# A change to a kernel

A Trainium2 kernel in raw Bass. Each change is traced through the code before it is run; then its result is given, and at the end why.

## The inputs

From the reference program:

~~~python
D_MODEL = 1024
BATCH = 1
SEQ = 1024
DEPTH = 1
N_META = 16
BLK = 128
WINDOW = 128
ROPE_THETA = 10000.0
EPS = 1e-6
NEG_INF = -1e30
SWA_HQ = 8
SWA_HKV = 2
SWA_G = SWA_HQ // SWA_HKV
SWA_DH = 64
DIFF_H = 8
DIFF_DQ = 32
DIFF_DV = 2 * DIFF_DQ
IN_WIDTHS = (SWA_HQ * SWA_DH, SWA_HKV * SWA_DH, SWA_HKV * SWA_DH,
             DIFF_H * 2 * DIFF_DQ, DIFF_H * 2 * DIFF_DQ, DIFF_H * DIFF_DV)
IN_WIDTH = 2304
MIX_WIDTH = SWA_HQ * SWA_DH + DIFF_H * DIFF_DV
N_EXPERTS = 32
TOP_K = 4
D_FF = D_MODEL
SWIGLU_LIMIT = 7.0
SWIGLU_ALPHA = 1.702
MOE_BLK = 128
kernel_name = "hymba_swa_sink_diffattn_gptoss_moe"
_drawn_inputs = setup_inputs
def setup_inputs(seed: int = 0) -> dict:
    key = jax.random.key(seed)
    ks = jax.random.split(key, 24)
    f32 = jnp.float32
    def nrm(k, shape, s):
        return jax.random.normal(k, shape, f32) * s
    def gain(k, shape):
        return 1.0 + 0.05 * jax.random.normal(k, shape, f32)
    return {
        "x": nrm(ks[0], (BATCH, SEQ, D_MODEL), 1.0),
        "meta_tokens": nrm(ks[1], (N_META, D_MODEL), 1.0),
        "g_attn": gain(ks[2], (DEPTH, D_MODEL)),
        "w_in": nrm(ks[3], (DEPTH, D_MODEL, IN_WIDTH), D_MODEL ** -0.5),
        "g_q_swa": gain(ks[4], (DEPTH, SWA_DH)),
        "g_k_swa": gain(ks[5], (DEPTH, SWA_DH)),
        "g_q_diff": gain(ks[6], (DEPTH, DIFF_DQ)),
        "g_k_diff": gain(ks[7], (DEPTH, DIFF_DQ)),
        "sink_swa": nrm(ks[8], (DEPTH, SWA_HQ), 0.5),
        "lambda_q1": nrm(ks[9], (DEPTH, DIFF_DQ), 0.1),
        "lambda_k1": nrm(ks[10], (DEPTH, DIFF_DQ), 0.1),
        "lambda_q2": nrm(ks[11], (DEPTH, DIFF_DQ), 0.1),
        "lambda_k2": nrm(ks[12], (DEPTH, DIFF_DQ), 0.1),
        "g_diff_head": gain(ks[13], (DEPTH, DIFF_DV)),
        "w_out": nrm(ks[14], (DEPTH, MIX_WIDTH, D_MODEL), MIX_WIDTH ** -0.5),
        "g_ffn": gain(ks[15], (DEPTH, D_MODEL)),
        "w_router": nrm(ks[16], (DEPTH, D_MODEL, N_EXPERTS), D_MODEL ** -0.5),
        "b_router": nrm(ks[17], (DEPTH, N_EXPERTS), 0.01),
        "w_mlp1": nrm(ks[18], (DEPTH, N_EXPERTS, D_MODEL, 2 * D_FF), D_MODEL ** -0.5),
        "b_mlp1": nrm(ks[19], (DEPTH, N_EXPERTS, 2 * D_FF), 0.02),
        "w_mlp2": nrm(ks[20], (DEPTH, N_EXPERTS, D_FF, D_MODEL), D_FF ** -0.5),
        "b_mlp2": nrm(ks[21], (DEPTH, N_EXPERTS, D_MODEL), 0.02),
    }
def setup_inputs(seed=0):
    import zlib
    import numpy as np
    out = dict(_drawn_inputs(seed))
    spreads = {}
    factors = {'g_q_swa': 5.522,
     'g_k_swa': 3.717,
     'sink_swa': 8.0,
     'lambda_q2': 3.492,
     'b_mlp1': 5.73,
     'b_mlp2': 6.584}
    for name, (base, spread) in spreads.items():
        noise = np.random.default_rng([zlib.crc32(name.encode()), seed]).standard_normal(out[name].shape)
        drawn = base * np.exp(spread * noise) if base else spread * noise
        out[name] = __import__('jax').numpy.asarray(drawn.astype(out[name].dtype))
    for name, factor in factors.items():
        out[name] = (out[name] * factor).astype(out[name].dtype)
    return out
~~~

## The kernel

This version passes the check below. Parts that the changes do not touch are left out, as marked.

~~~python
import math
from contextlib import ExitStack
import numpy as np
import concourse.bass as bass
from concourse import mybir
F32 = mybir.dt.float32
F32R = mybir.dt.float32r
I32 = mybir.dt.int32
U32 = mybir.dt.uint32
ALU = mybir.AluOpType
ACT = mybir.ActivationFunctionType
AX = mybir.AxisListType
P = 128
D = 1024
KC = D // P
SEQ = 1024
NT = SEQ // P
N_META = 16
KEYS = SEQ + N_META
EPS = 1e-6
EPS_HEAD = 1e-5
HQ, HKV, DH = 8, 2, 64
G = HQ // HKV
HD, DQ, DV = 8, 32, 64
LAMBDA_INIT = 0.8 - 0.6 * math.exp(0.0)
QA, KA, VA, QD, KD, VD, IN_W = 0, 512, 640, 768, 1280, 1792, 2304
R_KA, R_QD, R_KD, R_W = 512, 640, 1152, 1664
RC = R_W // P
N_EXP, TOP_K = 32, 4
LIMIT, ALPHA = 7.0, 1.702
GLU_LIMIT = LIMIT / (1.0 + math.exp(-ALPHA * LIMIT))
CAP = SEQ
JOB = 2 * P
FEW = P // 2
MAX_JOBS = N_EXP + SEQ * TOP_K // JOB - 1
# ... lines 36 to 38 left out
    n = [0]
    def step(ins):
        n[0] += 1
        ins.then_inc(sem, 1)
        eng.wait_ge(sem, n[0])
    return step
def release(nc, semaphores):
    nc.clear_and_free_semaphores(semaphores)
    nc.all_engine_barrier()
def project(nc, a, v_all, qk_dram):
    with ExitStack() as ctx:
        sb = lambda n, s, d=F32: ctx.enter_context(nc.sbuf_tensor(n, s, d))
        used = []
# ... lines 52 to 86 stand in the diff
                                                        sem("t2_done"), sem("rotated"))
# ... lines 88 to 116 stand in the diff
        def _(sp):
            def load_x(t):
                if t >= 2:
# ... lines 120 to 387 stand in the diff
    def __init__(self, nc, ctx):
        sb = lambda n, s, d=F32: ctx.enter_context(nc.sbuf_tensor(n, s, d))
        self.nc = nc
        self.w_sb = sb("w_out_sb", [P, KC, D])
        self.wr = sb("w_router_sb", [P, KC, N_EXP])
        self.br = sb("b_router_sb", [P, N_EXP])
        self.gd = sb("g_head_sb", [P, DV])
        self.gf = sb("g_ffn_sb", [P, D])
        self.cst = sb("cst", [P, C_W])
        self.ones = sb("ones", [P, P])
        self.landed = ctx.enter_context(nc.semaphore("route_landed"))
    def load(self, sp, a):
        landed = self.landed
        sp.dma_start(self.cst[:, :], a["consts"][:, :]).then_inc(landed, 16)
        sp.dma_start(self.gd[:, :], a["g_diff_head"][0, :].partition_broadcast(P)).then_inc(landed, 16)
        for c in range(2):
            sp.dma_start(self.w_sb[:, 4 * c:4 * c + 4, :],
                         a["w_out"][0, 512 * c:512 * c + 512, :].rearrange("(k p) n -> p k n", p=P)).then_inc(landed, 16)
        sp.dma_start(self.gf[:, :], a["g_ffn"][0, :].partition_broadcast(P)).then_inc(landed, 16)
        sp.dma_start(self.br[:, :], a["b_router"][0, :].partition_broadcast(P)).then_inc(landed, 16)
        with self.nc.allow_non_contiguous_dma("128 byte rows, once"):
            sp.dma_start(self.wr[:, :, :], a["w_router"][0].rearrange("(k p) n -> p k n", p=P)).then_inc(landed, 16)
        sp.dma_start(self.ones[:, :], a["ones"][:, :]).then_inc(landed, 16)
class DiffStacks:
    def __init__(self, nc, ctx):
        sb = lambda n, s, d=F32: ctx.enter_context(nc.sbuf_tensor(n, s, d))
        sem = lambda n: ctx.enter_context(nc.semaphore(n))
        self.q_st = sb("q_st", [P, 2, 2, SEQ], F32R)
        self.k_st = sb("k_st", [P, 2, 2, KEYS], F32R)
        self.ident = sb("ident2", [P, P])
        self.lam = sb("lam", [P, 4, DQ])
        self.const_landed = sem("const_landed2")
        self.st_sem = [sem(f"stack_landed{i}") for i in range(2)]
    def load_small(self, sp, a):
        sp.dma_start(self.ident[:, :], a["consts"][:, 0:P]).then_inc(self.const_landed, 16)
        for i, n in enumerate(("lambda_q1", "lambda_k1", "lambda_q2", "lambda_k2")):
            sp.dma_start(self.lam[:, i, :], a[n][0, :].partition_broadcast(P)).then_inc(self.const_landed, 16)
    def load_head(self, sp, qk_dram, h):
        for j in range(4):
            rows = slice(32 * j, 32 * j + 32)
            for buf, at, part, n in ((self.q_st, R_QD, j % 2, SEQ), (self.k_st, R_KD, j // 2, KEYS)):
                src = qk_dram[part, at + h * 64:at + h * 64 + 64, 0:n].rearrange("(s d) n -> d s n", s=2)
                sp.dma_start(buf[rows, h % 2, :, 0:n].bitcast(F32), src).then_inc(self.st_sem[h % 2], 16)
def attend_diff(nc, a, v_all, mixed, qk_dram, stacks, weights):
    with ExitStack() as ctx:
        sb = lambda n, s, d=F32: ctx.enter_context(nc.sbuf_tensor(n, s, d))
        sem = lambda n: ctx.enter_context(nc.semaphore(n))
        ps = lambda n, s: ctx.enter_context(nc.psum_tensor(n, s, F32))
        q_st, k_st, ident, lam = stacks.q_st, stacks.k_st, stacks.ident, stacks.lam
        const_landed, st_sem = stacks.const_landed, stacks.st_sem
        e = sb("e", [P, 2, 2, KEYS])
        dsb = sb("dsb", [P, 2, KEYS])
# ... lines 440 to 442 left out
        meta_s = sb("meta_s", [P, 2, 2 * NT, N_META])
# ... lines 444 to 454 left out
        S = lambda i: s_ps[i][:, :, :].rearrange("p b n -> p (b n)")
# ... lines 456 to 464 left out
        U = HD * NT
        NG = U // 4
        STEPS = U + 8
        block = ctx.enter_context(nc.Block())
        copied_in = lambda n: (n - 9) // 4 if n >= 9 and (n - 9) % 4 == 0 and (n - 9) // 4 < NG else None
        back_in = lambda n: copied_in(n - 1)
        order = [("scores", 0)]
        for n in range(STEPS):
            if 2 <= n <= U + 1:
                order.append(("meta", n - 2))
# ... lines 475 to 480 left out
        def _(sp):
# ... lines 482 to 486 left out
        def _(act):
# ... lines 488 to 495 left out
            for n in range(STEPS):
                for i in range(2):
                    if n < U:
# ... lines 499 to 503 left out
                        act.activation(e[:, n % 2, i, 0:SEQ], S(i), ACT.Exp, bias=nm[:, k:k + 1],
                                       accum_out=ls[:, n % 2, 0, i:i + 1]).then_inc(s_used, 1)
                        act.activation(e[:, n % 2, i, SEQ:KEYS], meta_s[:, (n // NT) % 2, 2 * (n % NT) + i, :], ACT.Exp,
                                       bias=nm[:, k:k + 1], accum_out=ls[:, n % 2, 1, i:i + 1]).then_inc(exp_done, 1)
# ... lines 508 to 511 left out
                if g is not None:
# ... lines 513 to 515 left out
                    act.copy(ot[:, :], o_ps[0:DV, :]).then_inc(ot_done, 1)
        @block.vector
        def _(dve):
            step = chained(dve, dve_chain)
            dve.wait_ge(const_landed, 16 * 5)
            for i in range(2):
                dve.tensor_tensor_reduce(lam[:, 2 * i, :], lam[:, 2 * i, :], lam[:, 2 * i + 1, :], 1.0, 0.0,
                                         ALU.mult, ALU.add, lw[:, i:i + 1]).then_inc(lam_dots, 1)
# ... lines 524 to 534 left out
            def maximum(n, i):
# ... lines 536 to 545 left out
                at = 2 * (n % NT) + i
# ... lines 547 to 593 left out
        def _(pool):
# ... lines 595 to 607 left out
        def _(pe):
# ... lines 609 to 679 left out
def attend_window(nc, a, v_all, mixed, qk_dram, stacks):
    with ExitStack() as ctx:
        sb = lambda n, s, d=F32: ctx.enter_context(nc.sbuf_tensor(n, s, d))
        sem = lambda n: ctx.enter_context(nc.semaphore(n))
# ... lines 684 to 692 left out
        ident = sb("ident3", [P, P])
# ... lines 694 to 696 left out
        xs = sb("xsink", [P, 2, G])
# ... lines 698 to 712 left out
        U = NT * HKV
        bands = [[t + d for d in (-1, 0, 1) if 0 <= t + d < NT] for t in range(NT)]
        which = [0 if t == 0 else 2 if t == NT - 1 else 1 for t in range(NT)]
        nchunk = [len(bands[u // HKV]) + 1 for u in range(U)]
        before = [sum(nchunk[:u]) for u in range(U + 1)]
# ... lines 718 to 720 left out
        def _(sp):
            def load_piece(i):
                (q0, q1), cols = pieces[i]
                for part in range(2):
                    rows = slice(64 * part, 64 * part + 64)
                    src = qk_dram[part, 0:HQ * DH, q0:q1].rearrange("(h d) n -> d h n", d=DH)
                    sp.dma_start(q_st[rows, :, q0:q1].bitcast(F32), src).then_inc(piece_landed[i], 16)
                    for twice in range(2):
                        for k0, k1 in cols:
                            src = qk_dram[part, R_KA:R_KA + HKV * DH, k0:k1].rearrange("(h d) n -> d h n", d=DH)
                            dst = k_st[64 * twice:64 * twice + 64, part, :, k0:k1]
# ... lines 732 to 743 left out
        def _(pe):
            pe.wait_ge(landed, 16 * 3)
            def scores(u):
# ... lines 747 to 750 left out
                k0, nb = bands[t][0] * P, (nchunk[u] - 1) * P
# ... lines 752 to 869 left out
        sb = lambda n, s, d=F32: ctx.enter_context(nc.sbuf_tensor(n, s, d))
        sem = lambda n: ctx.enter_context(nc.semaphore(n))
        ps = lambda n, s: ctx.enter_context(nc.psum_tensor(n, s, F32))
        w_sb, wr, br, gd, gf = weights.w_sb, weights.wr, weights.br, weights.gd, weights.gf
        cst, ones, landed = weights.cst, weights.ones, weights.landed
        xs = sb("xs4", [P, 2, D])
        hsq = sb("hsq", [P, HD * DV])
        hs = sb("hs4", [P, HD])
        hr = sb("hr4", [P, HD])
# ... lines 879 to 882 left out
        ss = sb("ss4", [P, NT])
        rs = sb("rs4", [P, NT])
        eps = sb("eps4", [P, 2])
# ... lines 886 to 894 left out
        dst = sb("dst", [P, NT, TOP_K])
# ... lines 896 to 909 left out
        hs_done, hstd_done, head_done = sem("hs4_done"), sem("hstd4_done"), sem("head_done")
        tm_ready, mt_a, mt_v = sem("tm_ready"), sem("mt_act"), sem("mt_dve")
        o_ready, h2_done = sem("o4_ready"), sem("h2_done")
        ss_done, std_done, v_done = sem("ss4_done"), sem("std4_done"), sem("v_done")
# ... lines 914 to 923 left out
            def load_x(t):
                if t >= 2:
                    sp.wait_ge(h2_done, 2 * (t - 1))
                sp.dma_start(xs[:, t % 2, :], a["x"][0, t * P:(t + 1) * P, :]).then_inc(x_sem[t % 2], 16)
# ... lines 928 to 960 left out
            def head_std(t):
                act.wait_ge(hs_done, t + 1)
                act.activation(hr[:, :], hs[:, :], ACT.Sqrt, bias=eps[:, 1:2], scale=1.0 / DV).then_inc(hstd_done, 1)
# ... lines 964 to 1003 left out
            def heads(t):
                m = mixed[:, t, 512:1024]
                v = m.rearrange("p (h d) -> p h d", d=DV)
                step(dve.tensor_tensor(hsq[:, :], m, m, ALU.mult))
                if t >= 1:
                    dve.wait_ge(head_done, t)
                dve.tensor_reduce(hs[:, :], hsq[:, :].rearrange("p (h d) -> p h d", d=DV), AX.X, ALU.add).then_inc(hs_done, 1)
                dve.wait_ge(hstd_done, t + 1)
                step(dve.reciprocal(hr[:, :], hr[:, :]))
                step(dve.tensor_tensor(v, v, hr[:, :].unsqueeze(2).broadcast_to((P, HD, DV)), ALU.mult))
                dve.tensor_tensor(v, v, gd[:, :].unsqueeze(1).broadcast_to((P, HD, DV)), ALU.mult).then_inc(head_done, 1)
# ... lines 1015 to 1027 left out
            def normalise(t):
                dve.wait_ge(std_done, t + 1)
                step(dve.reciprocal(rs[:, t:t + 1], rs[:, t:t + 1]))
                dve.scalar_tensor_tensor(out=vs[:, t % 2, :], in0=h2[:, t % 2, :], scalar=rs[:, t:t + 1], in1=gf[:, :],
                                         op0=ALU.mult, op1=ALU.mult).then_inc(v_done, 1)
# ... lines 1033 to 1176 left out
def experts(nc, a, jobs, onehot, v_dram, slot_dram, y_dram):
    with ExitStack() as ctx:
        sb = lambda n, s, d=F32: ctx.enter_context(nc.sbuf_tensor(n, s, d))
        sem = lambda n: ctx.enter_context(nc.semaphore(n))
        ps = lambda n, s: ctx.enter_context(nc.psum_tensor(n, s, F32))
        NP = 12
        RAW, SPL, AHEAD = 6, 4, 3
        PK = KC // 2
        raw = sb("raw", [P, RAW, PK * 512])
        whi = sb("whi", [P, SPL, PK * 512], F32R)
        wlo = sb("wlo", [P, SPL, PK * 512], F32R)
# ... lines 1188 to 1194 left out
        low = sb("low_rows", [FEW, 512])
# ... lines 1196 to 1204 left out
        ident = sb("ident5", [P, P])
# ... lines 1206 to 1208 left out
        G, LIN = 0, 1
        w_landed = [sem(f"w_landed{i}") for i in range(RAW)]
        const_landed, setup = sem("const_landed5"), sem("setup5")
        hi_done, lo_done, w_used = sem("hi_split"), sem("lo_split"), sem("w_used")
# ... lines 1213 to 1584 left out
            def product(bank, xh, xl, half, kc, s, at, few, start, stop):
                hi, lo = whi[:, s, at:at + 512], wlo[:, s, at:at + 512]
                if few and half:
                    ins = pe.matmul(bank, xh[:, 1, kc, :], hi, start=start, stop=stop, skip_group_check=True)
                    ins = pe.matmul(bank[0:FEW], xh[:, 1, kc, 0:FEW], lo, start=False, stop=stop, skip_group_check=True)
                    return ins
                pe.matmul(bank, xh[:, half, kc, :], hi, start=start, stop=False, skip_group_check=True)
                pe.matmul(bank, xh[:, half, kc, :], lo, start=False, stop=False, skip_group_check=True)
                return pe.matmul(bank, xl[:, half, kc, :], hi, start=False, stop=stop, skip_group_check=True)
# ... lines 1594 to 1689 left out
        sb = lambda n, s, d=F32: ctx.enter_context(nc.sbuf_tensor(n, s, d))
        sem = lambda n: ctx.enter_context(nc.semaphore(n))
# ... lines 1692 to 1724 left out
def build(nc, a, out):
    dram = lambda n, s, d=F32: nc.dram_tensor(n, s, d, kind="Internal").ap()
    qk_dram = dram("qk_dram", [2, R_W, KEYS])
# ... lines 1728 to 1730 left out
    with nc.sbuf_tensor("gates", [P, NT, TOP_K], F32) as gates, nc.sbuf_tensor("jobs", [1, 4, NJ], I32) as jobs, \
            nc.sbuf_tensor("onehot", [P, NJ], F32) as onehot:
        with nc.sbuf_tensor("v_all", [P, NT + 1, 640], F32) as v_all:
# ... lines 1734 to 1744 left out
    cols = []
# ... lines 1746 to 1784 left out
~~~

## The check

Each version is built for the chip and then run in the instruction-level simulator with its race detector on. The run must end, and the outputs must be finite and agree with the reference within bounds. A version can fail by a data race, a semaphore race, a deadlock, NaN or inf, wrong values, a read of memory that it has not written, or a refusal by the build. The simulator fills memory that was never written with NaN and refuses most reads of bytes that still belong to an earlier tile.

## Change 1, to the kernel above

~~~diff
--- before.py
+++ after.py
@@ -52,35 +52,53 @@
         def sem(n):
             used.append(nc.alloc_semaphore(n + "_in"))
             return used[-1]
-        w_sb = sb("w_in_sb", [P, KC, IN_W])
+        T = NT + 1
+        RAW, RING, GW = 4, 14, 512
+        LATE = 2 * KC - RING
+        groups = [(VD, VD + 512, None, 0, 0), (QD, QD + 512, R_QD, DQ, 0), (KD, KD + 512, R_KD, DQ, 1),
+                  (QA, QA + 512, 0, DH, 0), (KA, KA + 256, R_KA, DH, 1)]
+        NG = len(groups)
+        rows = [P] * NT + [N_META]
+        items = [(g, t) for g in range(NG) for t in range(T) if t < NT or groups[g][0] not in (QD, QA)]
+        NI = len(items)
+        first_of = [items.index((g, 0)) for g in range(NG)]
+        last_of = [max(i for i in range(NI) if items[i][0] == g) for g in range(NG)]
+        FH = first_of[1]
+        NP = NG * KC
+        raw = sb("w_in_raw", [P, RAW, GW])
+        whi = sb("w_in_hi", [P, RING, GW], F32R)
+        wlo = sb("w_in_lo", [P, RING, GW], F32R)
         xs = sb("xs", [P, 2, D])
-        us = sb("us", [P, 2, D])
-        ut = sb("ut", [P, 2, KC, P])
+        us = sb("us", [P, D])
+        ut_hi = sb("ut_hi", [P, KC, KEYS], F32R)
+        ut_lo = sb("ut_lo", [P, KC, KEYS], F32R)
         g_sb = sb("g_attn_sb", [P, D])
         rope = sb("rope_sb", [P, NT + 1, 96])
         gains = sb("gains_sb", [P, 2, DH])
         gaind = sb("gaind_sb", [P, 2, DQ])
         ident = sb("ident1", [P, P])
-        pr = sb("pr", [P, 2, IN_W])
-        qn = sb("qn", [P, R_W])
-        t1 = sb("t1", [P, R_W])
-        t2 = sb("t2", [P, R_W])
-        ro = sb("ro", [P, 2, R_W])
-        hi = sb("qk_hi", [P, 2, RC, P], F32R)
-        lo = sb("qk_lo", [P, 2, RC, P], F32R)
-        ss = sb("ss1", [P, NT + 1])
-        rs = sb("rs1", [P, NT + 1])
-        hs = sb("hs", [P, 42])
-        hr = sb("hr", [P, 42])
+        pr = sb("pr", [P, 2, GW])
+        sq = sb("sq", [P, GW])
+        qn = sb("qn", [P, 2, GW])
+        t1 = sb("t1", [P, GW])
+        t2 = sb("t2", [P, GW])
+        ro = sb("ro", [P, 2, GW])
+        hi = sb("qk_hi", [P, 2, 4, P], F32R)
+        lo = sb("qk_lo", [P, 2, 4, P], F32R)
+        ss = sb("ss1", [P, T])
+        rs = sb("rs1", [P, T])
+        hs = sb("hs", [P, 16])
+        hr = sb("hr", [P, 16])
         eps = sb("eps1", [P, 1])
         ptu = ctx.enter_context(nc.psum_tensor("ptu", [P, 2, 512], F32))
         ptq = ctx.enter_context(nc.psum_tensor("ptq", [P, 2, 512], F32))
         pp = ctx.enter_context(nc.psum_tensor("pp", [P, 4, 512], F32))
-        w_in_sem = [sem(f"w_landed{k}") for k in range(KC)]
+        w_landed = [sem(f"w_landed{k}") for k in range(RAW)]
+        w_hi, w_lo, w_used = sem("w_hi_split"), sem("w_lo_split"), sem("w_used")
         x_sem = [sem(f"x_landed{i}") for i in range(2)]
         const_landed, consts_set = sem("const_landed"), sem("consts_set")
         ss_done, std_done, rs_done, u_done = sem("ss_done"), sem("std_done"), sem("rs_done"), sem("u_done")
-        ut_ps, ut_a, ut_v = sem("u_transposed"), sem("ut_copied_act"), sem("ut_copied_dve")
+        ut_ps, uhi_done, ulo_done = sem("u_transposed"), sem("ut_hi_done"), sem("ut_lo_done")
         proj_ps, proj_out = sem("proj_ready"), sem("proj_copied")
         sq_done, hs_done, hstd_done = sem("head_squares"), sem("head_sums"), sem("head_std")
         qn_done, gain_done, t1_done, t2_done, ro_done = (sem("qn_done"), sem("gain_done"), sem("t1_done"),
@@ -88,29 +106,24 @@
         qk_ps, hi_done, lo_done = sem("qk_transposed"), sem("hi_done"), sem("lo_done")
         qk_stored = [sem(f"qk_stored{i}") for i in range(2)]
         dve_chain = sem("dve_chain1")
-        T = NT + 1
-        rows = [P] * NT + [N_META]
-        colgroups = [[(0, 512), (512, 1024), (1024, 1536), (1536, 2048), (2048, 2304)]] * NT + \
-                    [[(512, 768), (1280, 1792), (1792, 2304)]]
-        chunks = [list(range(RC))] * NT + [[4, 9, 10, 11, 12]]
-        tgroups = [[c[i:i + 4] for i in range(0, len(c), 4)] for c in chunks]
-        ngroups_before = [sum(len(x) for x in colgroups[:t]) for t in range(T + 1)]
-        ntg_before = [sum(len(x) for x in tgroups[:t]) for t in range(T + 1)]
-        turned_after = [{}] + [{2: (0, 1), 3: (2, 3)}] * (NT - 1) + [{2: (0, 1, 2, 3)}]
-        heads_a = [(0, 10)] * NT + [(8, 10)]
-        heads_d = [(0, 32)] * NT + [(16, 32)]
-        gain_ops = [4] * NT + [2]
-        def view_a(ap, t):
-            h0, h1 = heads_a[t]
-            return ap[:, h0 * DH:h1 * DH].rearrange("p (h d) -> p h d", d=DH)
-        def view_d(ap, t, base):
-            h0, h1 = heads_d[t]
-            return ap[:, base + h0 * DQ:base + h1 * DQ].rearrange("p (h d) -> p h d", d=DQ)
-        def halves(ap, t, base):
-            r = rows[t]
-            va = view_a(ap[0:r], t).rearrange("p h (s d) -> p h s d", s=2)
-            vd = view_d(ap[0:r], t, base).rearrange("p h (s d) -> p h s d", s=2)
-            return va, vd
+        def heads(i):
+            g, t = items[i]
+            c0, c1, at, d, gain = groups[g]
+            w = 2 * DH if c0 == KA else c1 - c0
+            return rows[t], w, d, gain, (0 if d == DH else 2 * 32)
+        def split_heads(ap, d):
+            return ap.rearrange("p (h d) -> p h d", d=d)
+        def split_halves(ap, d):
+            return ap.rearrange("p (h s d) -> p h s d", s=2, d=d // 2)
+        def cols(i):
+            t = items[i][1]
+            return slice(t * P, t * P + rows[t])
+        def late(i):
+            g, t = items[i]
+            out = [KC * g + k for k in range(KC - LATE, KC)] if i == first_of[g] and g else []
+            if g + 1 < NG and i - first_of[g] < KC - LATE:
+                out.append(KC * (g + 1) + i - first_of[g])
+            return out
         ctx.callback(release, nc, used)
         block = ctx.enter_context(nc.Block())
         @block.sync
@@ -120,268 +133,294 @@
                     sp.wait_ge(u_done, t - 1)
                 src = a["x"][0, t * P:(t + 1) * P, :] if t < NT else a["meta_tokens"][:, :]
                 sp.dma_start(xs[0:rows[t], t % 2, :], src).then_inc(x_sem[t % 2], 16)
+            def load_w(p):
+                g, k = divmod(p, KC)
+                c0, c1 = groups[g][0:2]
+                if p >= RAW:
+                    sp.wait_ge(w_lo, p - RAW + 1)
+                sp.dma_start(raw[:, p % RAW, 0:c1 - c0], a["w_in"][0, k * P:(k + 1) * P, c0:c1]
+                             ).then_inc(w_landed[p % RAW], 16)
+            def store(i):
+                h, (g, t) = i - FH, items[i]
+                r, w = heads(i)[0:2]
+                c = groups[g][2] // P
+                sp.wait_ge(hi_done, h + 1)
+                sp.wait_ge(lo_done, h + 1)
+                for part, buf in ((0, hi), (1, lo)):
+                    dst = qk_dram[part].rearrange("(c p) n -> p c n", p=P)[:, c:c + w // P, t * P:t * P + r]
+                    sp.dma_start(dst, buf[:, h % 2, 0:w // P, 0:r].bitcast(F32)).then_inc(qk_stored[h % 2], 16)
             load_x(0)
             sp.dma_start(g_sb[:, :], a["g_attn"][0, :].partition_broadcast(P)).then_inc(const_landed, 16)
             sp.dma_start(ident[:, :], a["consts"][:, 0:P]).then_inc(const_landed, 16)
+            for p in range(RAW):
+                load_w(p)
             load_x(1)
-            for k in range(KC):
-                sp.dma_start(w_sb[:, k, :], a["w_in"][0, k * P:(k + 1) * P, :]).then_inc(w_in_sem[k], 16)
-                if k == 0:
-                    sp.dma_start(rope[:, 0:NT, :], a["rope"][0:SEQ, :].rearrange("(t p) n -> p t n", p=P)
-                                 ).then_inc(const_landed, 16)
-                    sp.dma_start(rope[0:N_META, NT, :], a["rope"][SEQ:KEYS, :]).then_inc(const_landed, 16)
-                    for i, n in enumerate(("g_q_swa", "g_k_swa")):
-                        sp.dma_start(gains[:, i, :], a[n][0, :].partition_broadcast(P)).then_inc(const_landed, 16)
-                    for i, n in enumerate(("g_q_diff", "g_k_diff")):
-                        sp.dma_start(gaind[:, i, :], a[n][0, :].partition_broadcast(P)).then_inc(const_landed, 16)
+            sp.dma_start(rope[:, 0:NT, :], a["rope"][0:SEQ, :].rearrange("(t p) n -> p t n", p=P)
+                         ).then_inc(const_landed, 16)
+            sp.dma_start(rope[0:N_META, NT, :], a["rope"][SEQ:KEYS, :]).then_inc(const_landed, 16)
+            for i, n in enumerate(("g_q_swa", "g_k_swa")):
+                sp.dma_start(gains[:, i, :], a[n][0, :].partition_broadcast(P)).then_inc(const_landed, 16)
+            for i, n in enumerate(("g_q_diff", "g_k_diff")):
+                sp.dma_start(gaind[:, i, :], a[n][0, :].partition_broadcast(P)).then_inc(const_landed, 16)
+            for p in range(RAW, KC):
+                load_w(p)
             load_x(2)
-            stored = [0, 0]
-            for t in range(T):
-                r = rows[t]
-                if t + 3 < T:
-                    load_x(t + 3)
-                sp.wait_ge(hi_done, ntg_before[t + 1])
-                sp.wait_ge(lo_done, ntg_before[t + 1])
-                c0 = t * P
-                for part, buf in ((0, hi), (1, lo)):
-                    dst = qk_dram[part].rearrange("(c p) n -> p c n", p=P)[:, :, c0:c0 + r]
-                    for x0, x1 in ([(0, RC)] if t < NT else [(4, 5), (9, 13)]):
-                        sp.dma_start(dst[:, x0:x1, :], buf[:, t % 2, x0:x1, 0:r].bitcast(F32)).then_inc(qk_stored[t % 2], 16)
-                        stored[t % 2] += 16
+            for p in range(KC, KC + RAW):
+                load_w(p)
+            for m in range(NI + 5):
+                if m + 3 < T:
+                    load_x(m + 3)
+                for p in late(m) if m < NI else ():
+                    if p + RAW < NP:
+                        load_w(p + RAW)
+                if FH <= m - 4 < NI:
+                    store(m - 4)
             for i in range(2):
-                sp.wait_ge(qk_stored[i], stored[i])
-        stored_before = [0 if t < 2 else 32 * (t // 2) for t in range(T)]
+                sp.wait_ge(qk_stored[i], 32 * ((NI - FH + 1 - i) // 2))
         @block.scalar
         def _(act):
             def norm(t):
                 r = rows[t]
                 act.wait_ge(x_sem[t % 2], 16 * (t // 2 + 1))
-                if t >= 2:
-                    act.wait_ge(ut_ps, 2 * (t - 1))
-                act.activation(us[0:r, t % 2, :], xs[0:r, t % 2, :], ACT.Square, accum_out=ss[0:r, t:t + 1]).then_inc(ss_done, 1)
+                if t >= 1:
+                    act.wait_ge(ut_ps, t)
+                act.activation(us[0:r, :], xs[0:r, t % 2, :], ACT.Square, accum_out=ss[0:r, t:t + 1]).then_inc(ss_done, 1)
                 act.wait_ge(ss_done, t + 1)
                 act.wait_ge(consts_set, 1)
                 act.activation(rs[0:r, t:t + 1], ss[0:r, t:t + 1], ACT.Sqrt, bias=eps[0:r], scale=1.0 / D
                                ).then_inc(std_done, 1)
-            def copy_ut(t):
+            def high_w(p):
+                w = groups[p // KC][1] - groups[p // KC][0]
+                act.wait_ge(w_landed[p % RAW], 16 * (p // RAW + 1))
+                g, k = divmod(p, KC)
+                if k >= KC - LATE and g:
+                    act.wait_ge(w_used, LATE * (g - 1) + k - (KC - LATE) + 1)
+                elif g >= 2:
+                    act.wait_ge(proj_ps, last_of[g - 2] + 1)
+                act.copy(whi[:, p % RING, 0:w], raw[:, p % RAW, 0:w]).then_inc(w_hi, 1)
+            def high_u(t):
                 r = rows[t]
-                act.wait_ge(ut_ps, 2 * t + 1)
-                if t >= 2:
-                    act.wait_ge(proj_ps, ngroups_before[t - 1])
-                act.copy(ut[:, t % 2, 0:4, 0:r], ptu[:, 0, :].rearrange("p (c n) -> p c n", n=P)[:, :, 0:r]
-                         ).then_inc(ut_a, 1)
-            def copy_hi(t, groups):
-                r = rows[t]
-                if t >= 2:
-                    act.wait_ge(qk_stored[t % 2], stored_before[t])
-                for i in groups:
-                    cs = tgroups[t][i]
-                    n = ntg_before[t] + i
-                    act.wait_ge(qk_ps, n + 1)
-                    runs = [cs] if cs[-1] - cs[0] == len(cs) - 1 else [cs[:1], cs[1:]]
-                    at = 0
-                    for run in runs:
-                        ins = act.copy(hi[:, t % 2, run[0]:run[-1] + 1, 0:r],
-                                       ptq[:, n % 2, at * P:(at + len(run)) * P].rearrange("p (c n) -> p c n", n=P)[:, :, 0:r])
-                        at += len(run)
-                    ins.then_inc(hi_done, 1)
+                act.wait_ge(ut_ps, t + 1)
+                act.copy(ut_hi[:, :, t * P:t * P + r], ptu[:, :, :].rearrange("p b (c n) -> p (b c) n", n=P)[:, :, 0:r]
+                         ).then_inc(uhi_done, 1)
+            def evict(i):
+                g, t = items[i]
+                r, w = rows[t], groups[g][1] - groups[g][0]
+                act.wait_ge(proj_ps, i + 1)
+                if g == 0:
+                    act.copy(v_all[0:r, t, 128:640], pp[0:r, i % 4, 0:512]).then_inc(proj_out, 1)
+                else:
+                    h = i - FH
+                    if h >= 2:
+                        act.wait_ge(qn_done, h - 1)
+                        act.wait_ge(sq_done, h - 1)
+                    act.copy(pr[0:r, h % 2, 0:w], pp[0:r, i % 4, 0:w]).then_inc(proj_out, 1)
+            def head_std(i):
+                r, w, d = heads(i)[0:3]
+                act.wait_ge(hs_done, i - FH + 1)
+                act.activation(hr[0:r, 0:w // d], hs[0:r, 0:w // d], ACT.Sqrt, bias=eps[0:r], scale=1.0 / d
+                               ).then_inc(hstd_done, 1)
+            def high_qk(i):
+                h = i - FH
+                r, w = heads(i)[0:2]
+                act.wait_ge(qk_ps, h + 1)
+                if h >= 2:
+                    act.wait_ge(qk_stored[h % 2], 32 * (h // 2))
+                act.copy(hi[:, h % 2, 0:w // P, 0:r], ptq[:, h % 2, 0:w].rearrange("p (c n) -> p c n", n=P)[:, :, 0:r]
+                         ).then_inc(hi_done, 1)
             norm(0)
-            copy_ut(0)
+            for p in range(2):
+                high_w(p)
+            high_u(0)
+            for p in range(2, KC):
+                high_w(p)
             norm(1)
-            for t in range(T):
-                r = rows[t]
-                if t >= 2:
-                    act.wait_ge(ro_done, 4 * (t - 1))
-                for i, (c0, c1) in enumerate(colgroups[t]):
-                    n = ngroups_before[t] + i
-                    act.wait_ge(proj_ps, n + 1)
-                    act.copy(pr[0:r, t % 2, c0:c1], pp[0:r, n % 4, 0:c1 - c0]).then_inc(proj_out, 1)
-                    if i == 0 and t + 1 < T:
-                        copy_ut(t + 1)
-                    if i == 0 and t + 2 < T:
-                        norm(t + 2)
-                    if i in turned_after[t]:
-                        copy_hi(t - 1, turned_after[t][i])
-                act.wait_ge(hs_done, t + 1)
-                act.activation(hr[0:r, :], hs[0:r, :], ACT.Sqrt, bias=eps[0:r]).then_inc(hstd_done, 1)
-            copy_hi(T - 1, range(len(tgroups[T - 1])))
+            for m in range(NI + 5):
+                if 1 <= m <= NI:
+                    evict(m - 1)
+                if FH <= m - 4 < NI:
+                    high_qk(m - 4)
+                if m < NI:
+                    g, t = items[m]
+                    for p in late(m):
+                        high_w(p)
+                    if g == 0:
+                        if t + 1 < T:
+                            high_u(t + 1)
+                        if t + 2 < T:
+                            norm(t + 2)
+                if FH <= m - 1 < NI:
+                    head_std(m - 1)
         @block.vector
         def _(dve):
             step = chained(dve, dve_chain)
-            dve.memset(hs[:, :], 1.0)
             dve.memset(eps[:, :], EPS).then_inc(consts_set, 1)
-            dve.wait_ge(const_landed, 16 * 8)
-            step(dve.tensor_scalar(gains[:, 0, :], gains[:, 0, :], DH ** -0.5, None, ALU.mult))
-            step(dve.tensor_scalar(gaind[:, 0, :], gaind[:, 0, :], DQ ** -0.5, None, ALU.mult))
             def norm(t):
                 r = rows[t]
                 dve.wait_ge(std_done, t + 1)
                 dve.reciprocal(rs[0:r, t:t + 1], rs[0:r, t:t + 1]).then_inc(rs_done, 1)
                 dve.wait_ge(rs_done, t + 1)
-                if t >= 2:
-                    dve.wait_ge(ut_ps, 2 * (t - 1))
-                dve.scalar_tensor_tensor(out=us[0:r, t % 2, :], in0=xs[0:r, t % 2, :], scalar=rs[0:r, t:t + 1],
+                if t == 0:
+                    dve.wait_ge(const_landed, 16 * 8)
+                dve.scalar_tensor_tensor(out=us[0:r, :], in0=xs[0:r, t % 2, :], scalar=rs[0:r, t:t + 1],
                                          in1=g_sb[0:r, :], op0=ALU.mult, op1=ALU.mult).then_inc(u_done, 1)
-            def copy_ut(t):
+            def low_w(p):
+                w = groups[p // KC][1] - groups[p // KC][0]
+                dve.wait_ge(w_hi, p + 1)
+                dve.tensor_tensor(wlo[:, p % RING, 0:w], raw[:, p % RAW, 0:w], whi[:, p % RING, 0:w].bitcast(F32), ALU.subtract
+                                  ).then_inc(w_lo, 1)
+            def low_u(t):
                 r = rows[t]
-                dve.wait_ge(ut_ps, 2 * t + 2)
-                if t >= 2:
-                    dve.wait_ge(proj_ps, ngroups_before[t - 1])
-                dve.tensor_copy(ut[:, t % 2, 4:8, 0:r], ptu[:, 1, :].rearrange("p (c n) -> p c n", n=P)[:, :, 0:r]
-                                ).then_inc(ut_v, 1)
-            def head_sums(t):
-                r = rows[t]
-                (a0, a1), (d0, d1) = heads_a[t], heads_d[t]
-                dve.wait_ge(sq_done, 2 * (t + 1))
-                step(dve.tensor_reduce(hs[0:r, a0:a1], view_a(t1[0:r], t), AX.X, ALU.add))
-                step(dve.tensor_reduce(hs[0:r, 10 + d0:10 + d1], view_d(t1[0:r], t, R_QD), AX.X, ALU.add))
-                step(dve.tensor_scalar(hs[0:r, a0:a1], hs[0:r, a0:a1], 1.0 / DH, None, ALU.mult))
-                dve.tensor_scalar(hs[0:r, 10 + d0:10 + d1], hs[0:r, 10 + d0:10 + d1], 1.0 / DQ, None,
-                                  ALU.mult).then_inc(hs_done, 1)
-            def rotate(t):
-                r = rows[t]
-                (a0, a1), (d0, d1) = heads_a[t], heads_d[t]
-                dve.wait_ge(hstd_done, t + 1)
-                step(dve.reciprocal(hr[0:r, :], hr[0:r, :]))
-                if t >= 1:
-                    dve.wait_ge(t1_done, 2 * t)
-                    dve.wait_ge(t2_done, 4 * t)
-                dve.tensor_tensor(view_a(qn[0:r], t), view_a(pr[0:r, t % 2], t),
-                                  hr[0:r, a0:a1].unsqueeze(2).broadcast_to((r, a1 - a0, DH)), ALU.mult).then_inc(qn_done, 1)
-                dve.tensor_tensor(view_d(qn[0:r], t, R_QD), view_d(pr[0:r, t % 2], t, QD),
-                                  hr[0:r, 10 + d0:10 + d1].unsqueeze(2).broadcast_to((r, d1 - d0, DQ)), ALU.mult).then_inc(qn_done, 1)
-                dve.wait_ge(gain_done, sum(gain_ops[:t + 1]))
-                qa, qd = halves(qn, t, R_QD)
-                ta, td = halves(t1, t, R_QD)
-                sa, sd = halves(t2, t, R_QD)
-                oa, od = halves(ro[:, t % 2], t, R_QD)
-                for q, o, h, c, n in ((qa, ta, a1 - a0, 0, 32), (qd, td, d1 - d0, 64, 16)):
-                    cos = rope[0:r, t, c:c + n].unsqueeze(1).broadcast_to((r, h, n))
-                    for s in range(2):
-                        ins = dve.tensor_tensor(o[:, :, s, :], q[:, :, s, :], cos, ALU.mult)
-                    ins.then_inc(t1_done, 1)
-                dve.wait_ge(t1_done, 2 * (t + 1))
-                dve.wait_ge(t2_done, 4 * (t + 1))
-                if t >= 2:
-                    dve.wait_ge(qk_ps, ntg_before[t - 1])
-                for o, x, y in ((oa, ta, sa), (od, td, sd)):
-                    dve.tensor_tensor(o[:, :, 0, :], x[:, :, 0, :], y[:, :, 0, :], ALU.subtract).then_inc(ro_done, 1)
-                    dve.tensor_tensor(o[:, :, 1, :], x[:, :, 1, :], y[:, :, 1, :], ALU.add).then_inc(ro_done, 1)
-            def low(t):
-                r = rows[t]
-                if t >= 2:
-                    dve.wait_ge(qk_stored[t % 2], stored_before[t])
-                for i, cs in enumerate(tgroups[t]):
-                    n = ntg_before[t] + i
-                    dve.wait_ge(hi_done, n + 1)
-                    runs = [cs] if cs[-1] - cs[0] == len(cs) - 1 else [cs[:1], cs[1:]]
-                    at = 0
-                    for run in runs:
-                        k = slice(run[0], run[-1] + 1)
-                        ins = dve.tensor_tensor(lo[:, t % 2, k, 0:r],
-                                                ptq[:, n % 2, at * P:(at + len(run)) * P].rearrange("p (c n) -> p c n", n=P)[:, :, 0:r],
-                                                hi[:, t % 2, k, 0:r].bitcast(F32), ALU.subtract)
-                        at += len(run)
-                    ins.then_inc(lo_done, 1)
+                dve.wait_ge(uhi_done, t + 1)
+                n = slice(t * P, t * P + r)
+                dve.tensor_tensor(ut_lo[:, :, n], ptu[:, :, :].rearrange("p b (c n) -> p (b c) n", n=P)[:, :, 0:r],
+                                  ut_hi[:, :, n].bitcast(F32), ALU.subtract).then_inc(ulo_done, 1)
+            def head_sums(i):
+                r, w, d = heads(i)[0:3]
+                h = i - FH
+                dve.wait_ge(sq_done, h + 1)
+                if h >= 1:
+                    dve.wait_ge(hstd_done, h)
+                dve.tensor_reduce(hs[0:r, 0:w // d], split_heads(sq[0:r, 0:w], d), AX.X, ALU.add).then_inc(hs_done, 1)
+            def normalise(i):
+                r, w, d = heads(i)[0:3]
+                h, nh = i - FH, w // d
+                dve.wait_ge(hstd_done, h + 1)
+                step(dve.reciprocal(hr[0:r, 0:nh], hr[0:r, 0:nh]))
+                if h >= 2:
+                    dve.wait_ge(t2_done, 2 * (h - 1))
+                dve.tensor_tensor(split_heads(qn[0:r, h % 2, 0:w], d), split_heads(pr[0:r, h % 2, 0:w], d),
+                                  hr[0:r, 0:nh].unsqueeze(2).broadcast_to((r, nh, d)), ALU.mult).then_inc(qn_done, 1)
+            def rotate(i):
+                r, w, d, _, c = heads(i)
+                h, nh, t = i - FH, w // d, items[i][1]
+                dve.wait_ge(gain_done, h + 1)
+                q, x, y, o = (split_halves(b, d) for b in (qn[0:r, h % 2, 0:w], t1[0:r, 0:w], t2[0:r, 0:w], ro[0:r, h % 2, 0:w]))
+                cos = rope[0:r, t, c:c + d // 2].unsqueeze(1).broadcast_to((r, nh, d // 2))
+                for s in range(2):
+                    ins = dve.tensor_tensor(x[:, :, s, :], q[:, :, s, :], cos, ALU.mult)
+                ins.then_inc(t1_done, 1)
+                dve.wait_ge(t1_done, h + 1)
+                dve.wait_ge(t2_done, 2 * (h + 1))
+                if h >= 2:
+                    dve.wait_ge(qk_ps, h - 1)
+                dve.tensor_tensor(o[:, :, 0, :], x[:, :, 0, :], y[:, :, 0, :], ALU.subtract).then_inc(ro_done, 1)
+                dve.tensor_tensor(o[:, :, 1, :], x[:, :, 1, :], y[:, :, 1, :], ALU.add).then_inc(ro_done, 1)
+            def low_qk(i):
+                h = i - FH
+                r, w = heads(i)[0:2]
+                dve.wait_ge(hi_done, h + 1)
+                if h >= 2:
+                    dve.wait_ge(qk_stored[h % 2], 32 * (h // 2))
+                dve.tensor_tensor(lo[:, h % 2, 0:w // P, 0:r], ptq[:, h % 2, 0:w].rearrange("p (c n) -> p c n", n=P)[:, :, 0:r],
+                                  hi[:, h % 2, 0:w // P, 0:r].bitcast(F32), ALU.subtract).then_inc(lo_done, 1)
             norm(0)
-            copy_ut(0)
+            for p in range(2):
+                low_w(p)
+            low_u(0)
+            for p in range(2, KC):
+                low_w(p)
             norm(1)
-            for t in range(T):
-                if t + 1 < T:
-                    copy_ut(t + 1)
-                if t + 2 < T:
-                    norm(t + 2)
-                if t >= 1:
-                    low(t - 1)
-                head_sums(t)
-                rotate(t)
-            low(T - 1)
+            step(dve.tensor_scalar(gains[:, 0, :], gains[:, 0, :], DH ** -0.5, None, ALU.mult))
+            dve.tensor_scalar(gaind[:, 0, :], gaind[:, 0, :], DQ ** -0.5, None, ALU.mult).then_inc(consts_set, 1)
+            for m in range(NI + 5):
+                if FH <= m - 4 < NI:
+                    low_qk(m - 4)
+                if m < NI:
+                    g, t = items[m]
+                    for p in late(m):
+                        low_w(p)
+                    if g == 0:
+                        if t + 1 < T:
+                            low_u(t + 1)
+                        if t + 2 < T:
+                            norm(t + 2)
+                if FH <= m - 1 < NI:
+                    head_sums(m - 1)
+                    normalise(m - 1)
+                if FH <= m - 2 < NI:
+                    rotate(m - 2)
         @block.gpsimd
         def _(pool):
+            pool.wait_ge(consts_set, 2)
             pool.wait_ge(const_landed, 16 * 8)
-            for t in range(T):
-                r = rows[t]
-                (a0, a1), (d0, d1) = heads_a[t], heads_d[t]
-                pool.wait_ge(proj_out, ngroups_before[t + 1])
-                if t >= 1:
-                    pool.wait_ge(ro_done, 4 * t)
-                pool.tensor_tensor(view_a(t1[0:r], t), view_a(pr[0:r, t % 2], t), view_a(pr[0:r, t % 2], t),
-                                   ALU.mult).then_inc(sq_done, 1)
-                pool.tensor_tensor(view_d(t1[0:r], t, R_QD), view_d(pr[0:r, t % 2], t, QD),
-                                   view_d(pr[0:r, t % 2], t, QD), ALU.mult).then_inc(sq_done, 1)
-                vw = v_all[0:r, t, :]
-                pool.tensor_copy(vw[:, 0:128], pr[0:r, t % 2, VA:VA + 128])
-                pool.tensor_copy(vw[:, 128:640], pr[0:r, t % 2, VD:VD + 512])
-                pool.wait_ge(qn_done, 2 * (t + 1))
-                for h0, h1, g in ((0, 8, 0), (8, 10, 1)):
-                    if h0 >= a0:
-                        v = qn[0:r, h0 * DH:h1 * DH].rearrange("p (h d) -> p h d", d=DH)
-                        pool.tensor_tensor(v, v, gains[0:r, g, :].unsqueeze(1).broadcast_to((r, h1 - h0, DH)),
-                                           ALU.mult).then_inc(gain_done, 1)
-                for h0, h1, g in ((0, 16, 0), (16, 32, 1)):
-                    if h0 >= d0:
-                        v = qn[0:r, R_QD + h0 * DQ:R_QD + h1 * DQ].rearrange("p (h d) -> p h d", d=DQ)
-                        pool.tensor_tensor(v, v, gaind[0:r, g, :].unsqueeze(1).broadcast_to((r, h1 - h0, DQ)),
-                                           ALU.mult).then_inc(gain_done, 1)
-                pool.wait_ge(gain_done, sum(gain_ops[:t + 1]))
-                if t >= 1:
-                    pool.wait_ge(ro_done, 4 * t)
-                qa, qd = halves(qn, t, R_QD)
-                sa, sd = halves(t2, t, R_QD)
-                for q, o, h, c, n in ((qa, sa, a1 - a0, 32, 32), (qd, sd, d1 - d0, 80, 16)):
-                    sin = rope[0:r, t, c:c + n].unsqueeze(1).broadcast_to((r, h, n))
-                    for s in range(2):
-                        pool.tensor_tensor(o[:, :, s, :], q[:, :, 1 - s, :], sin, ALU.mult).then_inc(t2_done, 1)
+            def squares(i):
+                r, w = heads(i)[0:2]
+                h = i - FH
+                pool.wait_ge(proj_out, i + 1)
+                if h >= 1:
+                    pool.wait_ge(hs_done, h)
+                if items[i][0] == NG - 1:
+                    pool.tensor_copy(v_all[0:r, items[i][1], 0:128], pr[0:r, h % 2, 128:256])
+                pool.tensor_tensor(sq[0:r, 0:w], pr[0:r, h % 2, 0:w], pr[0:r, h % 2, 0:w], ALU.mult).then_inc(sq_done, 1)
+            def gain_and_sine(i):
+                r, w, d, gain, c = heads(i)
+                h, nh, t = i - FH, w // d, items[i][1]
+                pool.wait_ge(qn_done, h + 1)
+                v = split_heads(qn[0:r, h % 2, 0:w], d)
+                table = gains if d == DH else gaind
+                pool.tensor_tensor(v, v, table[0:r, gain, :].unsqueeze(1).broadcast_to((r, nh, d)), ALU.mult).then_inc(gain_done, 1)
+                pool.wait_ge(gain_done, h + 1)
+                if h >= 1:
+                    pool.wait_ge(ro_done, 2 * h)
+                q, y = split_halves(qn[0:r, h % 2, 0:w], d), split_halves(t2[0:r, 0:w], d)
+                sin = rope[0:r, t, c + d // 2:c + d].unsqueeze(1).broadcast_to((r, nh, d // 2))
+                for s in range(2):
+                    pool.tensor_tensor(y[:, :, s, :], q[:, :, 1 - s, :], sin, ALU.mult).then_inc(t2_done, 1)
+            for m in range(FH + 1, NI + 5):
+                if FH <= m - 1 < NI:
+                    squares(m - 1)
+                if FH <= m - 2 < NI:
+                    gain_and_sine(m - 2)
         @block.tensor
         def _(pe):
             def transpose_u(t):
                 r = rows[t]
                 pe.wait_ge(u_done, t + 1)
-                for b in range(2):
-                    if t >= 1:
-                        pe.wait_ge((ut_a, ut_v)[b], t)
-                    for c in range(4):
-                        k = 4 * b + c
-                        ins = pe.transpose(ptu[:, b, c * P:c * P + r], us[0:r, t % 2, k * P:(k + 1) * P], ident[0:r, 0:r])
-                    ins.then_inc(ut_ps, 1)
-            def transpose_qk(t, groups):
-                r = rows[t]
-                pe.wait_ge(ro_done, 4 * (t + 1))
-                for i in groups:
-                    n = ntg_before[t] + i
-                    if n >= 2:
-                        pe.wait_ge(lo_done, n - 1)
-                    for j, c in enumerate(tgroups[t][i]):
-                        ins = pe.transpose(ptq[:, n % 2, j * P:j * P + r], ro[0:r, t % 2, c * P:(c + 1) * P], ident[0:r, 0:r])
-                    ins.then_inc(qk_ps, 1)
-            def product(t, i, k):
-                r, (c0, c1), n = rows[t], colgroups[t][i], ngroups_before[t] + i
-                ins = pe.matmul(pp[0:r, n % 4, 0:c1 - c0], ut[:, t % 2, k, 0:r], w_sb[:, k, c0:c1],
-                                start=(k == 0), stop=(k == KC - 1))
-                if k == KC - 1:
+                if t >= 1:
+                    pe.wait_ge(ulo_done, t)
+                for k in range(KC):
+                    ins = pe.transpose(ptu[:, k // 4, (k % 4) * P:(k % 4) * P + r], us[0:r, k * P:(k + 1) * P], ident[0:r, 0:r])
+                ins.then_inc(ut_ps, 1)
+            def transpose_qk(i):
+                h = i - FH
+                r, w = heads(i)[0:2]
+                pe.wait_ge(ro_done, 2 * (h + 1))
+                if h >= 2:
+                    pe.wait_ge(lo_done, h - 1)
+                for c in range(w // P):
+                    ins = pe.transpose(ptq[:, h % 2, c * P:c * P + r], ro[0:r, h % 2, c * P:(c + 1) * P], ident[0:r, 0:r])
+                ins.then_inc(qk_ps, 1)
+            def products(i, k0, k1):
+                g, t = items[i]
+                r, w = rows[t], groups[g][1] - groups[g][0]
+                out = pp[0:r, i % 4, 0:w]
+                for k in range(k0, k1):
+                    s = (KC * g + k) % RING
+                    if i == first_of[g]:
+                        pe.wait_ge(w_lo, KC * g + k + 1)
+                    pe.matmul(out, ut_hi[:, k, cols(i)], whi[:, s, 0:w], start=(k == 0), stop=False)
+                    pe.matmul(out, ut_hi[:, k, cols(i)], wlo[:, s, 0:w], start=False, stop=False)
+                    ins = pe.matmul(out, ut_lo[:, k, cols(i)], whi[:, s, 0:w], start=False, stop=(k == KC - 1))
+                    if i == last_of[g] and k < LATE:
+                        ins.then_inc(w_used, 1)
+                if k1 == KC:
                     ins.then_inc(proj_ps, 1)
             pe.wait_ge(const_landed, 16 * 8)
             transpose_u(0)
-            pe.wait_ge(ut_a, 1)
-            pe.wait_ge(ut_v, 1)
-            for k in range(KC):
-                pe.wait_ge(w_in_sem[k], 16)
-                for i in range(4):
-                    product(0, i, k)
-            for t in range(T):
-                pe.wait_ge(ut_a, t + 1)
-                pe.wait_ge(ut_v, t + 1)
-                for i in range(len(colgroups[t])):
-                    n = ngroups_before[t] + i
-                    if n >= 4:
-                        pe.wait_ge(proj_out, n - 3)
-                        for k in range(KC):
-                            product(t, i, k)
-                    if i == 0 and t + 1 < T:
+            for m in range(NI + 3):
+                if m < NI:
+                    g, t = items[m]
+                    if g == 0:
+                        pe.wait_ge(ulo_done, t + 1)
+                    if m >= 4:
+                        pe.wait_ge(proj_out, m - 3)
+                    products(m, 0, KC // 2)
+                    if g == 0 and t + 1 < T:
                         transpose_u(t + 1)
-                    if i in turned_after[t]:
-                        transpose_qk(t - 1, turned_after[t][i])
-            transpose_qk(T - 1, range(len(tgroups[T - 1])))
+                    products(m, KC // 2, KC)
+                if FH <= m - 3 < NI:
+                    transpose_qk(m - 3)
 C_ID, C_TRI, C_EXP, C_BASE, C_JOB, C_STEP, C_W = 0, 128, 256, 288, 320, 384, 388
 class RouteWeights:
     LOADS = 8
~~~

### Trace

1. Hunks in order.
- Setup: `w_sb` becomes `raw` (4 slots), `whi`/`wlo` (14 slots); `ut` becomes `ut_hi`/`ut_lo` over all 1040 columns; `us` is single; `pr`, `qn`, `ro`, `hi`, `lo` are double at 512 columns; `sq`, `t1`, `t2` are single. PSUM stays `ptu` 2, `ptq` 2, `pp` 4 banks.
- Semaphores: `w_landed`, `w_hi`, `w_lo`, `w_used`, `uhi_done`, `ulo_done` come in; the per-tile tables give way to `items`, `late`, `heads`.
- sync: piece loads, x loads and stores in one loop.
- scalar: `high_w`, `high_u`, `evict`, `head_std`, `high_qk`.
- vector: `low_w`, `low_u`, `head_sums`, `normalise`, `rotate`, `low_qk`.
- gpsimd: `squares`, `gain_and_sine`, with the 128-column V copy.
- tensor: three products per chunk, and delayed transposes.

2. Tables. Group sizes are 9, 8, 9, 8, 9, so NI=43, `first_of`=[0,9,17,26,34], `last_of`=[8,16,25,33,42], FH=9, LATE=2, NP=40. `late(0..5)` gives 8..13; `late(9)` gives 14,15,16; `late(10..14)` gives 17..21; `late(17)` gives 22,23,24. Pieces come in ascending order, so counts such as `w_hi >= p+1` name the right piece.

3. Space. The old SBUF set is 73728+8192*3+4096+3456+1280+18432+19968+13312+26624+412 = 185884 bytes. The new one is 8192+57344+8192+4096+66560+4096+3456+1280+4096+2048+4096+4096+4096+8192+204 = 180044. It shrinks. PSUM is still eight banks. Closed.

4. Is a ring slot overwritten while the PE reads it? Piece 14 takes slot 0, last used by group 0, k=0. `act.wait_ge(w_used, LATE * (g - 1) + k - (KC - LATE) + 1)` asks 1, raised by item 8 at k=0 on the third matmul, after the `wlo` one. Piece 16 takes slot 2 and waits `proj_ps >= 9`, all of item 8. Piece 22 takes slot 8 (piece 8, group 1 k=0) and asks `w_used >= 3`, raised by item 16. Piece 32 takes slot 4 (piece 18, group 2) and waits `proj_ps` 26. Pieces 8 to 13 use fresh slots. DVE writes `wlo` only after `w_hi`, behind the same wait. Closed.

5. Raw slots. Load p waits `w_lo >= p-3`; that subtract followed the ACT copy of the same bytes. Each slot semaphore has one load in flight, so 16*(p//4+1) is exact. The last loads, 36 to 39, satisfy `p + RAW < NP`.

6. Can the startup deadlock? SP issues all eight constant loads before `load_w(4)`, the first load that waits. DVE `norm(0)` waits 128 on them, then low pieces 0 and 1. `load_x(2)` wants `u_done` 1; loads 8..11 want `w_lo` 5..8, reached without further SP work. PE item 0 does k=0..3, transposes u(1) after `ulo_done` 1 and `u_done` 2, then k=4..7. ACT `high_u(1)` waits `ut_ps` 2. At m=0 SP wants `w_lo` 9 for load 12; raw 8 is already requested and DVE serves it. No cycle.

7. Middle trip m=17. ACT needs `proj_ps` 17 and `qk_ps` 5 (item 13), which PE reaches at m=16; the latter needs `ro_done` 10, from DVE m=15. High pieces 22 and 23 need `w_used` 3 and 4 from item 16. Raw 22, 23, 24 were loaded at SP m=11, 12, 13. DVE runs `low_qk(13)`, then the low pieces, which PE item 17 takes at k=6 and 7. `rotate(15)` at DVE m=17 wants `qk_ps` 5, a PE m=16 event. No edge returns to a later trip.

8. u path. `us` is rewritten by the ACT Square only after `ut_ps >= t`, and DVE follows through `std_done`. `xs` reload waits `u_done t-1`. `ptu` is read by ACT, then DVE, and rewritten after `ulo_done t`; no two engines share the bank at once. Closed for t=8, with 16 rows and columns 1024:1040.

9. Head buffers. `pr[h%2]` is rewritten after `qn_done h-1` and `sq_done h-1`. The V copy reads `pr` just before the square on the same queue; each Q7 core takes its instructions in order on its own partitions, so `sq_done` covers it. `sq` waits `hs_done h`; `hs` waits `hstd_done h`; `qn` waits `t2_done 2(h-1)`; `t2` waits `ro_done 2h`; `ro` waits `qk_ps h-1`; `ptq` waits `lo_done h-1`; `hi` and `lo` wait for 32*(h//2) stored. Each names item h-2 for a double buffer or h-1 for a single one.

10. `hr` is rewritten by ACT for h after `hs_done h+1`. Does that cover DVE's read of `hr` in `normalise(h-1)`? That read precedes the `head_sums(h)` reduction on DVE's strict FIFO. Completion of the later instruction covers the read. The old code relied on the last of several instructions in the same way for `t1_done`.

11. `t1` is single and both written and read by DVE. For most trips the chained reciprocal wait lies between the `ro` reads and the next write. On the last trip, m=44, `normalise` is absent: `rotate(42)` writes `t1` after `rotate(41)` read it, with `low_qk(40)` between. This is write-after-read on one engine, not the read-after-write for which the Trainium skill's VectorE page demands a semaphore; a later write cannot pass a read in a strict FIFO with a drained pipe. How the detector models this case is not printed, so a little doubt stays.

12. Same-engine read-after-write. `hr` goes through `step`; `t1` through `t1_done`; gained `qn` through `gain_done`, waited by Pool and DVE; `rs` through `rs_done`. `gains` scaling is covered by `consts_set` 2 on Pool. The eps and table increments come in order from DVE, so ACT's wait for 1 means eps. Closed.

13. Values. VD goes to `v_all` columns 128:640; the KA group's 128:256 is VA and goes to 0:128. Row chunks are QD 5..8, KD 9..12, QA 0..3, KA 4. Sine starts at 32 or 80 as before. Sqrt now takes scale 1/d in place of the removed multiply. The three products drop only low times low. Final store counts: 34 items, 17 per parity, 544 each, as `32 * ((NI - FH + 1 - i) // 2)` gives.

14. PE legality. Outputs are at most 512 fp32, one bank. `start` is only at k=0 and `stop` on the last product; the transpose between halves goes to `ptu`. `pp` slot reuse waits `proj_out m-3`, the evict of item m-4. The DVE subtracts of `low_u` and `low_qk` have one PSUM input and one SBUF input. F32R operands are written by engine copies or subtracts as such.

15. Forecast: nothing found fails. The riskiest new access is the whi/wlo ring rewrite at pieces 14 and 15, closed by the `w_used` wait; the remaining doubt is the last `t1` write-after-read. The version should pass.

Verdict before the run: it passes the check (chance of passing: 84 in 100).

### Result

The version failed with a data race.

~~~text
RaceCondition: Single-core race (core 0)
WRITE(t1) without proper synchronization with prior op READ(t1) which is DVE instruction #334, but this WRITE is only synchronized with DVE instructions through #333.
Prior Instruction I-1548 : DVE TensorTensor wait:S[qk_transposed_in]>=31 out=[dt.float32@ro_set:[[1024, 128], [64, 2], [1, 32]]] in=[dt.float32@t1_set:[[512, 128], [64, 2], [1, 32]], dt.float32@t2_set:[[512, 128], [64, 2], [1, 32]]] op=AluOpType.subtract  update:S[rotated_in]++1
Current Instruction I-1554 : DVE TensorTensor wait:S[gain_done_in]>=34 out=[dt.float32@t1_set:[[512, 16], [64, 2], [1, 32]]] in=[dt.float32@qn_set+512:[[1024, 16], [64, 2], [1, 32]], dt.float32@rope_sb_set+768:[[864, 16], [0, 2], [1, 32]]] op=AluOpType.mult 
~~~

## Trying a fix

Step 11 names this place and wrongly clears it. The prior READ, DVE #334 with `qk_transposed_in`>=31, is the subtract of `rotate(41)` (h=32). The current WRITE, with `gain_done_in`>=34, is the cosine product of `rotate(42)` (h=33, 16 rows). At m=43 `normalise(42)` runs before `rotate(41)`, and m=44 has no `normalise`, so no `step` wait falls between. `low_qk(40)` and the `gain_done` wait do not cover the two `ro` operations; DVE is known complete only through #333. The change's single `t1` and its reordered loop set this off. DVE queue order does not satisfy the check. The repair must wait for both `ro` operations of item h-1, hence `ro_done` at 2*h. Placed inside `rotate`, it guards every trip rather than only the last. The other printed single buffers reused here, `sq`, `t2`, `hs` and `hr`, already have a wait.

~~~diff
--- before.py
+++ after.py
@@ -296,4 +296,6 @@
                 h, nh, t = i - FH, w // d, items[i][1]
                 dve.wait_ge(gain_done, h + 1)
+                if h >= 1:
+                    dve.wait_ge(ro_done, 2 * h)
                 q, x, y, o = (split_halves(b, d) for b in (qn[0:r, h % 2, 0:w], t1[0:r, 0:w], t2[0:r, 0:w], ro[0:r, h % 2, 0:w]))
                 cos = rope[0:r, t, c:c + d // 2].unsqueeze(1).broadcast_to((r, nh, d // 2))
~~~

`rotate(41)` raises `ro_done` to 66, and `rotate(42)` now waits for 2*33=66 before writing `t1`, so both reads are complete. The awaited increments come from earlier DVE instructions, whose own waits do not depend on the new one, so no cycle arises; the next increments follow the wait. No space is added. The remaining risk is a second fault in the last trips or a later phase, which the stopped run never reached; the traced waits there look complete. Chance of passing: 88 in 100.

The patched version passed the check.

The run confirms that the wait removes the race and brings no new failure; nothing was run on a chip. It cures the fault as checked. It adds an order only to the last rotation, since earlier trips already have the awaited reciprocal. "The change's single `t1`" is no novelty: the older kernel had one buffer too. The check found no other place to mend.

## Why change 1 failed

The rule is the detector's, read from the message: VectorE queue order does not order a write after a read.

Before the change, Pool wrote the squares into `t1` after `pool.wait_ge(ro_done, 4 * t)`, and DVE awaited `sq_done`. Moving them to `sq` cut that path. The old `rotate` also ran `step` on its reciprocal just before its cosine products. The change moved that step into `normalise`, which runs one trip before the `rotate` of the same item, so no `step` is left between the last two rotations. The `step`, if kept in `rotate`, would have ordered the pair.

A chip would probably be unharmed: the Trainium skill's PSUM page gives VectorE a strict FIFO queue, and two DVE instructions stand between each read of a half of `t1` in `rotate(41)` and the write of that half in `rotate(42)`. That is an inference, not run.

The trace in hindsight. Step 11 reached the exact pair and closed it wrongly: "a later write cannot pass a read in a strict FIFO with a drained pipe". It relied on queue order in place of a wait, though it kept a doubt about the detector. The kernel's own `chained` helper, which waits after each increment on the same engine, was a hint against leaning on queue order.

Step 11 had already found that `normalise` is absent at m=44. What remained was to trace the other waits of that trip back. The gain wait leads to `normalise(42)`, ahead of `rotate(41)`. The wait of `low_qk(40)` for `hi_done` 32 leads back to `ro_done` 64, while 66 is what the write needs.

Step 9 listed `sq`, `hs`, `qn`, `t2` and `ro` with their waits and left `t1` to step 11. Step 15 then ranked the weight ring as riskiest, although the doubt in step 11 was the only one left open. The byte totals and the final store count of 544 recount correctly.

To carry over. When a pipelined loop relies on another stage's chained wait to protect a single-buffered scratch tile on one engine, check the drain trips where that stage is guarded off. Trace each remaining wait back to the last reader, because this race detector does not accept VectorE queue order for a write after a read.
